# A change to a kernel

A Trainium2 kernel in raw Bass. Each change is traced through the code before it is run; then its result is given, and at the end why.

## The inputs

From the reference program:

~~~python
D_MODEL = 1024
BATCH = 1
SEQ = 512
DEPTH = 1
CHUNK = 64
N_META = 16
D_MIX = D_MODEL
HEAD_DIM = 64
LRU_WIDTH = D_MIX // 4
LRU_HEADS = LRU_WIDTH // HEAD_DIM
CONV_A = 4
LRU_C = 8.0
FOX_WIDTH = D_MIX // 2
FOX_HEADS = FOX_WIDTH // HEAD_DIM
Q_BLOCK = 128
RWKV_WIDTH = D_MIX - LRU_WIDTH - FOX_WIDTH
RWKV_HEADS = RWKV_WIDTH // HEAD_DIM
W_RANK = 64
A_RANK = 64
G_RANK = 128
V_RANK = 32
GN_EPS = 64e-5
A_COLS = 2 * LRU_WIDTH
B_COLS = 3 * FOX_WIDTH + FOX_HEADS
C_COLS = 3 * RWKV_WIDTH + W_RANK + A_RANK + G_RANK
D_IN = A_COLS + B_COLS + C_COLS
C_SPLITS = (RWKV_WIDTH, 2 * RWKV_WIDTH, 3 * RWKV_WIDTH, 3 * RWKV_WIDTH + W_RANK, 3 * RWKV_WIDTH + W_RANK + A_RANK)
D_FF = 2816
CONV_F = 3
EPS = 1e-6
DEPTH_2 = 2
GRID_W = 64
CTX_LEN = 256
A_Q_HEADS = 8
A_KV_HEADS = 2
A_GROUP = A_Q_HEADS // A_KV_HEADS
A_WINDOW = 128
A_BLOCK = 128
B_HEADS = 4
NA_ROWS = 8
NA_COLS = 16
C_CHANNELS = 256
C_CONV_WIDTH = 31
A_Q_W = A_Q_HEADS * HEAD_DIM
A_KV_W = A_KV_HEADS * HEAD_DIM
def setup_inputs(seed=0):
    out = dict(first_inputs(seed))
    for name, value in second_inputs(seed + 1).items():
        if name != "x":
            out[name + "_2"] = value
    return out
def setup_inputs(seed=0):
    import zlib
    import numpy as np
    out = dict(_drawn_inputs(seed))
    spreads = {}
    factors = {'lru_gate_a_b': 29.652,
     'lru_gate_x_b': 8.0,
     'rwkv_w_up': 8.0,
     'rwkv_ln_b': 5.088,
     'ctx_2': 7.267,
     'c_ctx_2': 2.995,
     'b_mod_2': 8.0,
     'a_sink_2': 42.024,
     'nat_bias_2': 64.0,
     'conv_b_2': 8.0,
     'conv_ln_g_2': 22.104,
     'conv_ln_b_2': 53.144}
    for name, (base, spread) in spreads.items():
        noise = np.random.default_rng([zlib.crc32(name.encode()), seed]).standard_normal(out[name].shape)
        drawn = base * np.exp(spread * noise) if base else spread * noise
        out[name] = jnp.asarray(drawn.astype(out[name].dtype))
    for name, factor in factors.items():
        out[name] = (out[name] * factor).astype(out[name].dtype)
    return out
~~~

## The kernel

This version passes the check below. Parts that the changes do not touch are left out, as marked.

~~~python
import collections
from contextlib import ExitStack
import numpy as np
import concourse.bass as bass
from concourse import mybir
F32 = mybir.dt.float32
ALU = mybir.AluOpType
ACT = mybir.ActivationFunctionType
AX = mybir.AxisListType
P = 128
D = 1024
KD = D // P
# ... lines 13 to 16 left out
HD = 64
# ... lines 18 to 22 left out
RW = 256
RW_HEADS = RW // HD
D_FF = 2816
FT = D_FF // P
CH = 16
NCH = T1 // CH
CPT = P // CH
# ... lines 30 to 48 left out
GRID_H = SEQ // GRID_W
# ... lines 50 to 55 left out
    at = NEAR_W * i - NEAR_W // 2
# ... lines 57 to 63 left out
    before = NEAR_KINDS[:NEAR_KINDS.index(i)]
    return sum(GRID_H * (b - a) for j in before for a, b in near_keys(j))
def constants():
    p = np.arange(P)
    f = np.float32
    parts = {}
    parts["ident"] = np.eye(P)
    parts["ones"] = np.ones((P, P))
    parts["fold"] = p[:, None] % 32 == np.arange(32)[None, :]
    parts["head_ones"] = (p[:, None] // HD == p[None, :] // HD)
    parts["head_mean"] = (p[:, None] % 32 // 16 == p[None, :] // HD) / 16
    parts["causal"] = np.where(p[None, :] <= p[:, None], 0, -NEG)
    same = p[:, None] // CH == p[None, :] // CH
    upper = same & (p[:, None] < p[None, :])
    upper_in = same & (p[:, None] <= p[None, :])
    lower = same & (p[:, None] > p[None, :])
# ... lines 80 to 86 stand in the diff
    parts["iota"] = np.broadcast_to(np.arange(CAP_L), (P, CAP_L))
    parts["token"] = p[:, None] + P * np.arange(NT2)[None, :]
    parts["low_half"] = (p[:, None] % HD) // CAP_C
    parts["band"] = np.concatenate([np.where(p[None, :] >= p[:, None], 0, -NEG), np.zeros((P, P + CTX)),
                                    np.where(p[None, :] <= p[:, None], 0, -NEG)], 1)
    rot = np.zeros((P, P))
    for m in range(P):
        first = (m % 32) < 16
        rot[m + 16 if first else m - 16, m] = -1.0 if first else 1.0
    parts["rot"] = rot
    n_freq = HD // 4
    inv = (f(10000.0) ** (-np.arange(n_freq, dtype=f) / f(n_freq))).astype(f)
    t = np.arange(SEQ)
# ... lines 100 to 103 left out
    parts["cos"] = np.cos(ang)
    parts["sin"] = np.sin(ang)
    masks = []
    for i, a, b in NEAR_PIECES:
        c0 = np.clip(NEAR_W * i + p % NEAR_W - NA_COLS // 2, 0, GRID_W - NA_COLS)[:, None]
        kc = np.arange(a, b)[None]
        masks.append(np.where((kc >= c0) & (kc < c0 + NA_COLS), 0, -NEG))
    parts["near_mask"] = np.concatenate(masks, 1)
    both = ("ident", "ones", "fold")
    first = [n for i, n in enumerate(parts) if i < first_only and n not in both]
    second = ["iota", "token", "low_half", "band"]
    inputs = [n for n in parts if n not in both and n not in first and n not in second]
    packed = []
    for names in (both, first, second, inputs):
        at, n = {}, 0
        for name in names:
            at[name] = (n, parts[name].shape[1])
            n += parts[name].shape[1]
        packed.append((np.ascontiguousarray(np.concatenate([np.asarray(parts[x], f) for x in names], 1)), at))
# ... lines 123 to 134 left out
    at, n = {}, 0
    for name in names:
        at[name] = n
# ... lines 138 to 160 left out
    def free(self, ins):
        ins.then_inc(self.sem, 1)
        self.n += 1
# ... lines 164 to 168 left out
class Stream:
    def __init__(self, ring, loaded, chunks, slots):
# ... lines 171 to 178 left out
        self.before, self.turn = [], []
        last = {}
        for n, s in enumerate(slots):
            self.before.append(last.get(s))
            self.turn.append(1 if s not in last else self.turn[last[s]] + 1)
# ... lines 184 to 200 left out
        for dst, src in self.ahead:
# ... lines 202 to 217 left out
def split(off, width):
    out, at = [], 0
    while at < width:
        n = min(width - at, BANK - (off + at) % BANK)
        out.append((at, n))
        at += n
    return out
def products(k, groups, evacuate, beside=None):
    nc = k.nc
    ready, free_v, free_s = k.sig["product"], k.sig["taken_v"], k.sig["taken_s"]
    places = groups[0]["places"]
    def turn(i):
        return i // 2 + 1
    with nc.Block() as block:
        @block.tensor
        def _(pe):
            for i, g in enumerate(groups):
# ... lines 235 to 250 left out
        def _(dve):
# ... lines 252 to 254 left out
            for i in range(0, len(groups), 2):
                dve.wait_ge(ready.sem, ready.of(i + 1))
                finish(steps, free_v.sem, evacuate(k, "v", i, steps))
            dve.wait_ge(free_v.sem, free_v.of((len(groups) + 1) // 2))
        @block.scalar
        def _(act):
# ... lines 261 to 263 left out
            for i in range(1, len(groups), 2):
                act.wait_ge(ready.sem, ready.of(i + 1))
                finish(steps, free_s.sem, evacuate(k, "s", i, steps))
            if len(groups) > 1:
                act.wait_ge(free_s.sem, free_s.of(len(groups) // 2))
# ... lines 269 to 271 left out
    ready.close(len(groups))
    free_v.close((len(groups) + 1) // 2)
    free_s.close(len(groups) // 2)
# ... lines 275 to 281 left out
def copy_out(k, who, out, src, scale=None, bias=None):
# ... lines 283 to 296 left out
    return nc.scalar.activation(out, src, ACT.Identity, **kw)
# ... lines 298 to 321 left out
        l, at = batch // 2, n * (batch % 2)
        dst = k.mod[:, l, at:at + n, :].rearrange("p (j b) w -> p j b w", b=2)
        src = bank[:, 2 * P:2 * P + 64].rearrange("p (b j w) -> p j b w", b=2, w=2)[:, 0:self.BATCH]
# ... lines 325 to 327 left out
def attention(k, pairs, prob, before=None):
# ... lines 329 to 334 left out
    with ExitStack() as ctx:
# ... lines 336 to 340 left out
        S = [k.psf[:, 2 * BANK * h:2 * BANK * (h + 1)] for h in range(2)]
# ... lines 342 to 346 left out
        with nc.Block() as block:
# ... lines 348 to 449 left out
            def _(act):
# ... lines 451 to 458 left out
                def copies(i):
# ... lines 460 to 464 left out
                    act.copy(probT[0:u["turn"], i % 2, 0:2 * nt, 0:u["n"]],
# ... lines 466 to 482 left out
def first_norm(k, xt, hT, dram, tables):
    nc, c1 = k.nc, k.c1
    ps = k.ps
# ... lines 486 to 492 left out
    with ExitStack() as ctx:
# ... lines 494 to 501 left out
        with nc.Block() as block:
# ... lines 503 to 518 left out
            def _(act):
# ... lines 520 to 529 left out
                for i in BY_ACT:
                    act.wait_ge(turned.sem, turned.of(2 * i + 2))
                    for j in range(4):
                        steps.free(act.activation(target(i, 1)[:, j, :], result(i, 1)[:, j, :], ACT.Identity,
# ... lines 534 to 572 left out
    for t, n, at in order:
# ... lines 574 to 579 left out
def first_block(k):
    nc = k.nc
    stream, c1 = k.stream, k.c1
    with ExitStack() as outer:
        hT = k.hT
        with ExitStack() as ctx:
            sb = k.alloc(ctx)
            OT = sb("OT", [P, 2, T1])
# ... lines 588 to 627 left out
def mixer_inputs(k, sb, hT, OT, G, bonusT, kap, bet, kti, rho, bend, kend, vv, Wend, forget):
    nc, c1, c, stream = k.nc, k.c1, k.c, k.stream
    ps = k.ps
# ... lines 631 to 649 left out
    at = 8 * T1
# ... lines 651 to 662 left out
    FORGET, FIRST_STORE = 12, 13
# ... lines 664 to 667 left out
        bank = 4 + 2 * (j % 2)
        return ps[:, bank:bank + 2, 0:HALF1]
    with nc.Block() as block:
        @block.tensor
        def _(pe):
            def project(i):
                n, j, kind, x = jobs[i]
# ... lines 675 to 679 left out
                if kind == "meta":
# ... lines 681 to 685 left out
                elif kind == "v":
# ... lines 687 to 691 left out
                else:
                    m = FOX_HEADS if kind == "forget" else P
                    lhs = (lambda c_: wf[:, c_, :]) if kind == "forget" else column_chunk(k, n, j)
                    for c_ in range(KD):
                        for h in range(2):
                            mm = pe.matmul(ps[0:m, bank + h, 0:HALF1], lhs(c_), hT[:, c_, h * HALF1:(h + 1) * HALF1],
# ... lines 698 to 701 left out
                if kind == "meta":
# ... lines 703 to 742 left out
        def _(act):
            steps = k.steps(act, "s")
            def evacuate(i):
                n, j, kind, x = jobs[i]
# ... lines 747 to 749 left out
                if kind == "mix":
                    y = act.activation(halves(pc[:, x, 1:T1 + 1]), src, ACT.Identity)
                elif kind == "xa":
                    y = act.activation(halves(xa[:, x, PAD:]), src, ACT.Identity)
                elif kind == "ya":
                    y = act.activation(halves(ya[:, x, :]), src, ACT.Gelu_apprx_tanh)
                elif kind == "forget":
                    y = act.activation(halves(f0), src[0:FOX_HEADS], ACT.Identity, bias=c1("fox_f_bias", 0)[0:FOX_HEADS])
                else:
# ... lines 759 to 762 left out
                    if kind == "meta":
                        for half in range(2):
                            b = slice(32 * half, 32 * half + N_META)
                            y = act.activation(stage[b, m % STAGES, 0:256], ps[b, bank, 0:256], ACT.Identity)
                            if half == 0:
                                steps(y)
                    elif kind == "v":
                        t = tokens[j][1]
                        y = act.activation(stage[0:t, m % STAGES, 0:256], ps[0:t, bank, 0:256], ACT.Identity)
                    else:
                        y = act.activation(halves(stage[:, m % STAGES, :]), src, ACT.Identity,
                                           scale=-HD ** -0.5 if kind == "q" else 1.0)
# ... lines 775 to 778 left out
            def store(m):
                n, j, kind, x = jobs[FIRST_STORE + m]
                if kind == "meta":
# ... lines 782 to 786 left out
                elif kind == "v":
                    t, at = tokens[j][1], SPILL_V + j * FOX_W + 256 * x
                    y = act.dma_start(k.spill[0:t, at:at + 256], stage[0:t, m % STAGES, 0:256])
                else:
                    at = (SPILL_Q if kind == "q" else SPILL_K) + x * T1
# ... lines 792 to 801 left out
            steps(act.activation(softplus[:, 1, :], softplus[:, 0, :], ACT.Identity, bias=k.one))
            act.activation(softplus[:, 2, :], softplus[:, 1, :], ACT.Ln).then_inc(logged.sem, 1)
            for i in range(len(jobs)):
# ... lines 805 to 816 left out
                elif i == 4:
                    for g in range(2):
                        read(4 + g, G[:, g, :], ACT.Identity)
# ... lines 820 to 830 left out
                elif i == FORGET:
                    act.wait_ge(forgot.sem, forgot.of(1))
                    steps(act.activation(f1, f1, ACT.Exp))
                    steps(act.activation(f2, f1, ACT.Identity, bias=k.one[0:FOX_HEADS]))
# ... lines 835 to 851 left out
        def _(dve):
            steps = k.steps(dve, "v")
            def shift(i):
# ... lines 855 to 858 left out
                steps(dve.tensor_tensor(d, pc[:, t, 0:T1], x, ALU.subtract))
# ... lines 860 to 875 left out
            dve.tensor_tensor(sg, cum[:, :, :], sg, ALU.subtract).then_inc(decays.sem, 1)
            for g in range(2):
                e = cum[:, g, CH - 1:T1:CH].unsqueeze(2).to_broadcast([P, NCH, CH])
                steps.free(dve.tensor_tensor(bend[:, g, :].rearrange("p (c t) -> p c t", t=CH), e,
                                             cum[:, g, :].rearrange("p (c t) -> p c t", t=CH), ALU.subtract))
# ... lines 881 to 893 left out
            steps(dve.tensor_copy(Wend[:, :, :], rho[:, :, CH - 1:T1:CH]))
# ... lines 895 to 933 left out
            steps(dve.tensor_tensor(f0, f0, f3, ALU.subtract))
# ... lines 935 to 970 left out
    decays.close(3)
    exps.close(4)
    for s in (squares, crossed, conved, forgot, scaled, doubled, rooted, mixed):
        s.close(1)
def delta_tiles(k, sb, OT, kap, bet, kti, rho, bend, kend, vv, Wend, modulation, decay):
    nc, c = k.nc, k.c
    ps = k.ps
    H = RW_HEADS
    NT = NTL + 1
    ns = [P] * NTL + [N_META]
    m = k.h1[:, :, :].rearrange("p a c -> p (a c)")[:, 0:5 * H * P].rearrange("p (a h t) -> p a h t", a=5, h=H)
    q = sb("pw", [P, 3, H, P])
# ... lines 983 to 990 stand in the diff
    fT = sb("fT", [P, 2, 2, CPT, HD])
    xs = sb("xs", [P, 2, 4, HD])
    made, moved, lifted, widened = (k.sig[n] for n in ("made", "moved", "lifted", "widened"))
    chained, stepped, written = (k.sig[n] for n in ("chained", "stepped", "out_taken"))
    multiplied, collected = k.sig["multiplied"], k.sig["collected"]
    MADE, CHAIN, OUT, MOD = 0, 4, 6, 7
# ... lines 997 to 1002 stand in the diff
        out = []
        def pe1(pe):
            for a, src in enumerate((kap, bend, kend, vv)):
                for g in range(2):
                    mm = pe.transpose(ps[0:n, a // 2, (a % 2) * RW + g * P:(a % 2) * RW + g * P + P], src[:, g, ts], c("ident"))
            return mm
        def tokens(e, copy, a):
            return [copy(tkn[0:n, 2 * a:2 * a + 2, :], ps[0:n, a, :].rearrange("p (a c) -> p a c", a=2))]
        out.append((pe1, lambda dve: tokens(dve, dve.tensor_copy, 0), lambda act: tokens(act, act.copy, 1)))
        def grams(kinds):
            def pe2(pe):
                for a, (l, r) in enumerate(kinds):
# ... lines 1015 to 1021 left out
        def masked(mask, dsts, bank):
            def f(dve):
                res = []
                for a, dst in enumerate(dsts):
                    for p in range(2):
                        src = ps[0:n, bank + p, a * 256:(a + 1) * 256].rearrange("p (g t) -> p g t", g=2)[:, :, 0:n]
                        mk = c(mask)[0:n, a * P:a * P + n].unsqueeze(1).to_broadcast([n, 2, n])
                        res.append(dve.tensor_tensor(m[0:n, dst, 2 * p:2 * p + 2, 0:n], src, mk, ALU.mult))
                return res
            return f
        out.append((grams(((bet, kap), (kti, kap), (bet, rho), (kti, rho))),
                    lambda dve: masked("mask_u", (0, 2), 0)(dve) + masked("mask_o", (3, 4), 2)(dve), None))
        out.append((grams(((kap, bet),)), masked("mask_l", (1,), 0), None))
        def mm4(bank, lhs, rhs):
            def f(pe):
                for h in range(H):
                    mm = pe.matmul(ps[0:n, bank, h * P:h * P + n], lhs[0:n, h, 0:n], rhs[0:n, h, 0:n], start=True, stop=True,
# ... lines 1039 to 1052 left out
        def head_cols(p, g):
            return slice(g * P + p * HD, g * P + p * HD + HD)
        def by_head(bank, col, lhs, rhs, a):
            def f(pe):
                for p in range(2):
                    for g in range(2):
                        s = head_cols(p, g)
                        mm = pe.matmul(ps[0:n, bank, col + s.start:col + s.stop], lhs[0:n, 2 * p + g, 0:n], rhs[0:n, a, s],
# ... lines 1061 to 1063 left out
        out.append((both(mm4(0, UT, U), mm4(1, U, UT)),
                    lambda dve: [dve.tensor_copy(v(U2), bank4(0)), dve.tensor_tensor(v(R), v(U), eye, ALU.add)],
                    lambda act: [act.copy(v(U2T), bank4(1))]))
        out.append((both(mm4(0, U2T, R), mm4(1, U2T, U2), mm4(2, U2, U2T)),
                    lambda dve: [dve.tensor_tensor(v(R), bank4(0), v(R), ALU.add), dve.tensor_copy(v(U), bank4(1))],
                    lambda act: [act.copy(v(UT), bank4(2))]))
        out.append((both(mm4(0, UT, R), mm4(1, U, UT)),
                    lambda dve: [dve.tensor_tensor(v(R), bank4(0), v(R), ALU.add)],
                    lambda act: [act.copy(v(U2T), bank4(1))]))
        out.append((both(mm4(0, U2T, R), by_head(1, 0, m[:, 2], tkn, 3)),
                    lambda dve: [dve.tensor_tensor(v(R), bank4(0), v(R), ALU.add)],
                    lambda act: [act.copy(w[0:n, 2, :], ps[0:n, 1, 0:RW])]))
        out.append((both(by_head(0, 0, R, tkn, 0), by_head(0, RW, R, w, 2)),
                    lambda dve: [dve.tensor_copy(w[0:n, 0:2, :], ps[0:n, 0, :].rearrange("p (a c) -> p a c", a=2))], None))
        def pe9(pe):
            for g in range(2):
                for p in range(2):
                    s, h = head_cols(p, g), 2 * p + g
                    o = ps[HD * p:HD * p + HD, 0, g * P:g * P + n]
                    pe.matmul(o, w[0:n, 0, s], m[0:n, 3, h, 0:n], start=True, stop=True, skip_group_check=True)
                    o = ps[HD * p:HD * p + HD, 1, g * P:g * P + n]
                    pe.matmul(o, tkn[0:n, 3, s], m[0:n, 4, h, 0:n], start=True, stop=False, skip_group_check=True)
                    mm = pe.matmul(o, w[0:n, 1, s], m[0:n, 3, h, 0:n], start=False, stop=True, skip_group_check=True)
            return mm
# ... lines 1088 to 1116 stand in the diff
    at = lambda t, s: S * t + s + 1
    shared = [(t, s) for t in range(NT) for s in range(S) if lists[t][s][2]]
    at_act = lambda t, s: sum(x <= (t, s) for x in shared)
    chunks = lambda t: range(CPT * t, CPT * t + ns[t] // CH) if 0 <= t < NT else ()
    slots = []
    for t in range(NT + 1):
        for s in range(S):
            link = CPT * (t - 1) + s
            slots.append((t if t < NT else None, s, link if link in chunks(t - 1) else None))
    rows = sb("rows", [P, 2 * P])
    BATCH, BATCHES = modulation.BATCH, modulation.batches
    copied, folded = k.sig["copied"], k.sig["folded"]
    with nc.Block() as block:
        @block.tensor
        def _(pe):
# ... lines 1132 to 1141 left out
            def link(i):
                t, ch = i // CPT, i % CPT
                it = t % 2
                pe.wait_ge(stepped.sem, stepped.of(i + 1))
                if ch == 0:
# ... lines 1147 to 1150 left out
                for p in range(2):
                    b = slice(HD * p, HD * p + HD)
                    for g in range(2):
                        if i + 1 < NCH:
                            mm = pe.matmul(ps[b, CHAIN + i % 2, g * HD:(g + 1) * HD], aT[b, it, g, ch, :], xs[b, g, i % 4, :],
# ... lines 1156 to 1158 left out
                for p in range(2):
                    b = slice(HD * p, HD * p + HD)
                    for g in range(2):
                        mm = pe.matmul(ps[b, OUT, g * P + ch * CH:g * P + ch * CH + CH], xs[b, g, i % 4, :],
                                       gT[b, it, g, ch * CH:ch * CH + CH], start=True, stop=True, skip_group_check=True)
                if i + 1 in (CPT * (t + 1), NCH):
# ... lines 1165 to 1183 left out
        def _(dve):
# ... lines 1185 to 1189 left out
            for n, (t, s, i) in enumerate(slots):
# ... lines 1191 to 1195 left out
                if i is not None:
                    u, ch = i // CPT, i % CPT
                    if i + 1 < NCH:
                        dve.wait_ge(chained.sem, chained.of(i + 1))
                        dve.tensor_tensor(xs[:, :, (i + 1) % 4, :], ps[:, CHAIN + i % 2, 0:2 * HD].rearrange("p (g j) -> p g j", g=2),
                                          fT[:, u % 2, :, ch, :], ALU.add).then_inc(stepped.sem, 1)
                    if i + 1 in (CPT * (u + 1), NCH):
# ... lines 1203 to 1205 left out
                                          hT_[:, u % 2, :, 0:m_], ALU.add).then_inc(written.sem, 1)
                batch, j = divmod(n, BATCH + 1)
                if batch < BATCHES and j == BATCH:
                    dve.wait_ge(folded.sem, folded.of(batch + 1))
                    modulation.collect(dve, batch, ps[:, MOD, :]).then_inc(collected.sem, 1)
            dve.wait_ge(written.sem, written.of(NT))
            dve.wait_ge(collected.sem, collected.of(BATCHES))
        @block.scalar
        def _(act):
            steps = k.steps(act, "s")
            def expand(t):
                n = ns[t]
                if t >= 1:
# ... lines 1219 to 1226 stand in the diff
            steps.tell(copied.sem)
            for n, (t, s, i) in enumerate(slots):
                if t is not None and lists[t][s][2]:
                    act.wait_ge(made.sem, made.of(at(t, s)))
                    for x in lists[t][s][2](act):
                        steps.free(x)
                    steps.tell(lifted.sem)
                batch, j = divmod(n, BATCH + 1)
                if batch < BATCHES and j == BATCH - 1:
                    act.wait_ge(multiplied.sem, multiplied.of(BATCH * (batch + 1)))
                    if batch:
                        act.wait_ge(folded.sem, folded.of(batch))
                    act.copy(rows[:, :], ps[:, MOD, 0:2 * P]).then_inc(copied.sem, 1)
# ... lines 1240 to 1261 left out
def group_norm(k, sb, OT, bonusT, G):
    nc, c, c1, ps = k.nc, k.c, k.c1, k.ps
# ... lines 1264 to 1270 left out
    with nc.Block() as block:
        @block.tensor
        def _(pe):
# ... lines 1274 to 1286 left out
            for g in range(2):
                for h in range(2):
                    b = slice(32 * (2 * g + h), 32 * (2 * g + h) + 32)
# ... lines 1290 to 1326 left out
def log1p_fix(dve, steps, z, w, lnw, tmp):
    steps(dve.tensor_scalar(tmp, w, -1.0, None, ALU.add))
    steps(dve.tensor_tensor(tmp, z, tmp, ALU.subtract))
# ... lines 1330 to 1332 left out
def forgetting(k, qT, kT, v, decay, mixT):
# ... lines 1334 to 1336 left out
        at, n = place[t]
# ... lines 1338 to 1342 left out
    for t in reversed(range(5)):
        at, n = place[t]
        width = at + n
        for hp in range(FOX_HEADS // 2):
            heads = [slice(HD * h, HD * h + HD) for h in range(2)]
            pairs.append(dict(n=n, width=width, sink=None, turn=P if t else N_META, before=None if hp else forbid(t),
                              scores=[[(0, qT[b, hp, at:at + n], kT[b, hp, 0:width])] for b in heads],
                              adds=[[(0, decay[0:n, 2 * hp + h, 0:width])] for h in range(2)],
                              tiles=[(place[s][0], slice(0, place[s][1])) for s in range(t + 1)],
# ... lines 1352 to 1357 left out
def mix_out(k, sb, mixT, OT, hT):
    nc, c, c1, ps, psf, stream = k.nc, k.c, k.c1, k.ps, k.psf, k.stream
# ... lines 1360 to 1363 left out
    lhs = lambda c_, at, n: (mixT[:, c_, at:at + n] if c_ < 6 else OT[:, c_ - 6, at:at + n])
# ... lines 1365 to 1383 left out
    with nc.Block() as block:
        @block.tensor
        def _(pe):
            def project(e):
# ... lines 1388 to 1390 left out
                for half in range(2):
                    for c_ in range(KD):
                        mm = pe.matmul(ps[0:n, bank_of(e) + half, :], lhs(c_, at, n), weights(half, c_), start=c_ == 0,
# ... lines 1394 to 1409 left out
            for half in range(2):
                for c_ in range(KD):
                    q = 32 * (c_ % 4)
                    mm = pe.matmul(ps[q:q + 32, 6 + half, :], lhs(c_, 0, 32), weights(half, c_), start=c_ < 4, stop=c_ >= 4,
# ... lines 1414 to 1432 left out
        def _(act):
# ... lines 1434 to 1439 left out
            def norm(e):
# ... lines 1441 to 1448 left out
                act.activation(un[0:n, e % 2, :], y[0:n, j, :], ACT.Identity, scale=ssq[0:n, 1, e:e + 1]).then_inc(normed.sem, 1)
            def move(e):
                at, n, j = tiles[e]
                act.wait_ge(turned.sem, turned.of(e + 1))
                for i in range(4):
                    steps.free(act.activation(hT[:, 4 + i, at:at + n], ps[:, turned_bank(e) + 1, i * P:i * P + n], ACT.Identity,
                                              scale=c1("norm_ffn_pre", 4 + i)))
                steps.tell(moved_s.sem)
            steps(act.activation(eps[:, :], k.one, ACT.Identity, scale=RMS_EPS))
            act.wait_ge(made.sem, made.of(1))
            steps.free(act.copy(part[:, :, :], ps[:, 6:8, :]))
# ... lines 1460 to 1520 left out
def feed_down(k, sb, actT):
    nc, c, ps, psf, stream = k.nc, k.c, k.ps, k.psf, k.stream
# ... lines 1523 to 1544 left out
    with nc.Block() as block:
# ... lines 1546 to 1596 left out
        def _(act):
# ... lines 1598 to 1603 left out
            def norm(t):
# ... lines 1605 to 1607 left out
                act.activation(u[:, t, :], y[:, t, :], ACT.Identity, scale=rstd[:, t:t + 1],
                               bias=shift[:, t:t + 1]).then_inc(normed.sem, 1)
            def move(t):
                act.wait_ge(turned.sem, turned.of(turns.index(t) + 1))
                w = int(t >= NTL)
                for c_ in range(4, KD):
                    steps.free(act.activation(uT[:, c_, P * t:P * t + P], ps[:, bank_of[t] + 1, (c_ - 4) * P:(c_ - 3) * P],
                                              ACT.Identity, scale=mod[:, KD + c_, w:w + 1], bias=mod[:, c_, w:w + 1]))
                steps.tell(moved_s.sem)
            steps.free(act.activation(eps[:, 0:1], k.one, ACT.Identity, scale=RMS_EPS))
            steps(act.activation(eps[:, 1:2], k.one, ACT.Identity, scale=LN_EPS))
# ... lines 1619 to 1693 left out
def feed_up(k, sb, hT, actT):
# ... lines 1695 to 1701 left out
    with nc.Block() as block:
# ... lines 1703 to 1719 left out
        def _(act):
# ... lines 1721 to 1725 left out
            for j in range(FT):
# ... lines 1727 to 1729 left out
                for gv in range(2):
                    b = 4 * (j % 2) + 2 * gv
                    steps.free(act.copy(halves(raw[:, j % 2, gv, :]), k.ps[:, b:b + 2, 0:HALF]))
# ... lines 1733 to 1774 left out
        at = {n: (const2, v) for n, v in CONSTS[2][1].items()}
        first, k.at = k.c, at
# ... lines 1777 to 1788 left out
def norm_tiles(k, nt, x, residual=None, summed=None, to_next=None, store=None, keep=None, back=None):
# ... lines 1790 to 1801 left out
    with ExitStack() as ctx:
# ... lines 1803 to 1814 left out
        with nc.Block() as block:
# ... lines 1816 to 1842 left out
            def _(dve):
# ... lines 1844 to 1868 left out
                for t in range(nt + 1):
# ... lines 1870 to 1872 left out
                    if s >= 0:
                        if first:
                            r = inverse(0, s, rooted)
                            steps(dve.scalar_tensor_tensor(x[:, s, :], sum_of(s), mv[:, 0, s, 0:1], gb[:, 0, :], ALU.subtract,
# ... lines 1877 to 1901 left out
            def _(act):
                steps = k.steps(act, "s")
                for t in range(nt + 2):
# ... lines 1905 to 1912 left out
                    if to_next and 0 <= t - 1 < nt:
                        s = t - 1
                        act.wait_ge(shifted.sem, shifted.of(s + 1))
                        act.activation(u[:, s, :], x[:, s, :], ACT.Identity, scale=rstd[:, 1, s:s + 1],
                                       bias=shift[:, s:s + 1]).then_inc(normed.sem, 1)
                    if to_next and t >= 2:
                        s = t - 2
                        act.wait_ge(made.sem, made.of(s + 1))
                        for c_ in range(KD // 2 if s >= nt - TAIL else 0, KD):
                            steps.free(act.activation(*turned_of(s, c_), ACT.Identity,
# ... lines 1923 to 1953 left out
def last_norm(k, nt, x, total, gb, placed):
    nc, sg = k.nc, k.sig
    ready, totalled, meant, rooted, normed, stored, loads = (sg[n] for n in ("product", "squared", "meant", "rooted", "normed", "stored", "load"))
    with ExitStack() as ctx:
# ... lines 1958 to 1962 left out
        with nc.Block() as block:
# ... lines 1964 to 1973 left out
            def _(act):
                steps = k.steps(act, "s")
                steps(act.activation(eps[:, :], k.one, ACT.Identity, scale=LN_EPS))
                steps(act.activation(rstd[:, 0:1], eps[:, :], ACT.Sqrt))
                for t in range(nt):
                    r = rstd[:, t:t + 1]
                    act.wait_ge(ready.sem, ready.of(t + 1))
                    act.activation(x[:, t, :], sum_of(t), ACT.Identity, accum_out=mean[:, t:t + 1]).then_inc(totalled.sem, 1)
# ... lines 1982 to 2116 left out
def project2(k, sb, uT, nq, qa, ka, qb, kb, va, vb, cin, pad, z, zt, raw, bias, vt, tmp):
    nc, c, c2, stream = k.nc, k.c, k.c2, k.stream
    ps, psf = k.ps, k.psf
# ... lines 2120 to 2128 left out
    scale = -HD ** -0.5
# ... lines 2130 to 2140 left out
    with nc.Block() as block:
        @block.tensor
        def _(pe):
            def project(i):
                n, j, dst, size, kind = jobs[i]
# ... lines 2146 to 2150 left out
                if kind == "tokens":
# ... lines 2152 to 2208 left out
        def _(act):
            steps = k.steps(act, "s")
            def evacuate(i):
                n, j, dst, size, kind = jobs[i]
                bank = 2 * (i % 2)
                act.wait_ge(ready.sem, ready.of(i + 1))
                if kind == "tokens":
                    x = act.activation(dst, ps[:, bank, 0:dst.shape[1]], ACT.Identity)
                elif kind in ("near", "near_q"):
                    half = size // 2
                    parts = []
                    for h in range(2):
                        r0, n_rows = h * half // GRID_W, min(half, SEQ - h * half) // GRID_W
                        src = ps[:, bank + h, 0:n_rows * GRID_W]
                        parts += (near_queries if kind == "near_q" else near_keys_of)(dst[:, 0:SEQ], src, r0, r0 + n_rows)
                    if size > SEQ:
                        parts.append((dst[:, SEQ:size], ps[:, bank + 1, SEQ - half:half]))
                    for out, src in parts[:-1]:
                        steps.free(act.activation(out, src, ACT.Identity, scale=scale if kind == "near_q" else 1.0))
                    steps.join()
                    x = act.activation(*parts[-1], ACT.Identity, scale=scale if kind == "near_q" else 1.0)
                else:
                    half = size // 2
                    out, src = dst[:, 0:size].rearrange("p (h t) -> p h t", h=2), ps[:, bank:bank + 2, 0:half]
                    if kind == "gate":
                        x = act.activation(out, src, ACT.Sigmoid)
                    else:
                        x = act.activation(out, src, ACT.Identity, scale=1.0 if kind is None else kind)
# ... lines 2237 to 2252 left out
        def _(dve):
# ... lines 2254 to 2290 left out
            for t in range(ntq):
                steps.free(dve.tensor_scalar(zt[:, t, :], zp[:, t, :], mv[:, t, 0:1], rstd[:, t:t + 1], ALU.subtract, ALU.mult))
# ... lines 2293 to 2301 left out
            for _, lo, hi in NEAR_PIECES:
# ... lines 2303 to 2305 left out
                steps.free(dve.tensor_tensor(out, mask, src, ALU.subtract))
# ... lines 2307 to 2330 left out
def mixers(k, sb, ntq, qa, ka, qb, kb, va, vb, mixT, bias, prob):
# ... lines 2332 to 2335 left out
    tile = lambda w: slice(P * w, P * w + P)
    ctx = slice(SEQ, T2)
# ... lines 2338 to 2340 left out
    for t in range(ntq):
        if t < NTL:
            w0, w1 = max(0, t - 1), min(NTL - 1, t + 1)
            near = slice(P * w0, P * (t + 1))
            pieces, order = [near, ctx], list(range(w0, t + 1)) + [NTL, NTL + 1]
            if w1 > t:
                pieces.append(tile(w1))
                order.append(w1)
# ... lines 2349 to 2352 left out
        tiles = [(P * i, slice(0, P)) for i in range(len(order))]
        starts = [sum(x.stop - x.start for x in pieces[:i]) for i in range(len(pieces))]
        heads = [slice(HD * h, HD * h + HD) for h in range(2)]
        for g in range(4):
            pairs.append(dict(n=P, width=width, sink=nsink[:, :, g], turn=P, tiles=tiles,
# ... lines 2358 to 2360 left out
        for hp in range(2):
            mine = lambda i, h: vb[:, i, P * hp + HD * h:P * hp + HD * h + HD]
            if t >= NTL:
                pairs.append(dict(n=P, width=CTX, sink=None, turn=P, tiles=[(0, slice(0, P)), (P, slice(0, P))],
# ... lines 2365 to 2367 left out
            wide = [GRID_H * (hi - lo) for lo, hi in near_keys(t)]
            edge = {0: slice(0, HD), NTL: slice(HD, P)}
            keys = [(t + i, edge.get(t + i, slice(0, P))) for i in range(2)]
            lo, near = near_place(t), sum(wide)
            pieces = [(at, slice(P * (m % NTL) + x.start, P * (m % NTL) + x.stop)) for at, (m, x) in zip((0, wide[0]), keys)]
            if pieces[0][1].stop == pieces[1][1].start:
                pieces = [(0, slice(pieces[0][1].start, pieces[1][1].stop))]
            pieces.append((near, ctx))
            tiles = [(0, keys[0][1]), (near - P, keys[1][1])] + [(near + P * i, slice(0, P)) for i in range(2)]
            values = [[mine(m % NTL, h)[x] for m, x in keys] + [mine(NTL + i, h) for i in range(2)] for h in range(2)]
            pairs.append(dict(n=P, width=near + CTX, sink=None, turn=P, tiles=tiles, values=values,
# ... lines 2379 to 2382 left out
def project_out(k, mixT, z, ntq):
    chunks = [k.stream.take() for _ in range(N_OUT2)]
    ready = k.sig["product"]
    def products_(pe, t, half, bank):
# ... lines 2387 to 2393 left out
        for c_ in range(KD):
            w = k.stream.slot(pair[c_ // 4]).rearrange("p (k c) -> p k c", k=4)
            lhs = mixT[:, c_, P * t:P * t + P] if c_ < 6 else z[:, c_ - 6, conv_column(t):conv_column(t) + P]
            mm = pe.matmul(bank, lhs, w[:, c_ % 4, :], start=c_ == 0, stop=c_ == KD - 1)
# ... lines 2398 to 2400 left out
def experts(k, sb, l, x, mod, ntq, moe, u, uT):
    nc, c, c2 = k.nc, k.c, k.c2
    ps, psf = k.ps, k.psf
# ... lines 2404 to 2454 left out
    with nc.Block() as block:
        @block.tensor
        def _(pe):
            def listing(n, m, at, lhs, lo, tiles, cols, first=0):
                for t in range(tiles):
                    mm = pe.matmul(ps[first:first + m, MISC + 1, at:at + cols], lhs(t), table[:, lo + t, n, 3 - cols:3],
# ... lines 2461 to 2482 left out
            def turn_latents(n):
# ... lines 2484 to 2486 left out
                for ch in range(KD):
                    mm = pe.transpose(psf[:, MISC * BANK + ch * P:MISC * BANK + (ch + 1) * P], rows[:, 0, ch * P:(ch + 1) * P],
                                      c("ident"))
                mm.then_inc(xs_turned.sem, 1)
            def turn_context(n):
                for ch in range(KD):
                    mm = pe.transpose(ps[:, CU, ch * HD:(ch + 1) * HD], rows[0:HD, 1, ch * P:(ch + 1) * P],
                                      c("ident")[0:HD, 0:HD])
                mm.then_inc(xs_turned.sem, 1)
            def gather(n):
                pe.wait_ge(choice.sem, choice.of(n + 1))
                for ch in range(KD):
                    for t in range(NTL):
                        mm = pe.matmul(psf[:, UB * BANK + ch * P:UB * BANK + (ch + 1) * P], u[:, t, ch * P:(ch + 1) * P],
# ... lines 2501 to 2603 left out
        def _(dve):
# ... lines 2605 to 2636 left out
            def take_sources(n):
# ... lines 2638 to 2644 left out
                for par in range(2):
                    b = slice(HD * par, HD * par + HD)
                    steps.free(dve.tensor_copy(gates[b, n, 0:1], got[b, par:par + 1]))
                steps.tell(indexed.sem)
            def take_targets(n):
# ... lines 2650 to 2654 left out
                for par in range(2):
                    b = slice(HD * par, HD * par + HD)
                    steps.free(dve.tensor_copy(gates[b, n, 1:2], got[b, 5 + par:6 + par]))
                steps.tell(weighed.sem)
            def modulate(n):
                dve.wait_ge(xs_turned.sem, xs_turned.of(PARTS * n + 1))
                for ch in range(KD):
                    at = MISC * BANK + ch * P
                    steps.free(dve.tensor_scalar(xsL[:, ch, :, :].rearrange("p a s -> p (a s)"), psf[:, at:at + P],
                                                 mod[:, 4 * KD + ch, 0:1], mod[:, 3 * KD + ch, 0:1], ALU.mult, ALU.add))
# ... lines 2665 to 2725 left out
        def _(act):
            steps = k.steps(act, "s")
            def modulate(n):
                dst, m, part, bank = (xsC, HD, 1, CU) if G else (xsL, P, 0, UB)
                act.wait_ge(xs_turned.sem, xs_turned.of(PARTS * (n + 1)))
                for ch in range(KD):
                    at = bank * BANK + ch * m
                    steps.free(act.activation(dst[:, ch, :, :].rearrange("p a s -> p (a s)"), psf[:, at:at + m], ACT.Identity,
                                              scale=mod[:, 4 * KD + ch, part:part + 1], bias=mod[:, 3 * KD + ch, part:part + 1]))
                steps.tell(xs_.sem)
            modulate(0)
            for n in range(PAIRS):
# ... lines 2738 to 2741 left out
                if not G or n == LAST:
                    act.wait_ge(gtr.sem, gtr.of(1 if G else n + 1))
                    steps.free(act.copy(gtL[:, gate_place(n), :, :], ps[:, MISC, :].rearrange("p (t q) -> p t q", t=NTL)))
                    if C:
                        steps.free(act.copy(gtC[:, :, :, :], ps[:, MISC + 1, :].rearrange("p (t h q) -> p t h q", t=2, h=2)))
                    steps.tell(gts.sem)
                act.wait_ge(htr.sem, htr.of(PARTS * n + 1))
                act.copy(htL[:, :, :], psf[:, GB * BANK:(GB + 2) * BANK].rearrange("p (k s) -> p k s", k=KD)).then_inc(hts.sem, 1)
                if C:
                    act.wait_ge(htr.sem, htr.of(PARTS * n + 2))
                    act.copy(htC[:, :, :], ps[:, CG, :].rearrange("p (k s) -> p k s", k=4)).then_inc(hts.sem, 1)
# ... lines 2753 to 2756 left out
        if G:
            @block.gpsimd
            def _(pool):
# ... lines 2760 to 2767 left out
                def sum_up(n):
                    for par in range(2):
                        b = slice(HD * par, HD * par + HD)
# ... lines 2771 to 2817 left out
def route(k, sb, spare, uT, aff, pos, ntq, x, mod, moe, growL, growC):
    nc, c, c2 = k.nc, k.c, k.c2
    made, moved, low = k.sig["made"], k.sig["moved"], k.sig["low"]
    ps = k.ps
    nx = sb("nx", [P, NT2])
    BOTH = 32 + N_EXP if ntq > NTL else N_EXP
    affT, work, one = (x[0:BOTH, 0:SEQ] for x in spare[0:3])
    best = sb("best", [BOTH, 8])
    places = [(t, slice(0, N_EXP), P * t) for t in range(NTL)] + [(t, slice(32, BOTH), P * (t - NTL)) for t in range(NTL, ntq)]
    diag = spare[3][:, :].rearrange("p (i a q) -> p i a q", i=2, a=4)
# ... lines 2828 to 2835 left out
    halved, part = k.sig["halved"], spare[4]
    half = ntq * P // 2
    with nc.Block() as block:
# ... lines 2839 to 2869 left out
        def _(act):
            steps = k.steps(act, "s")
            def gate_row(i):
# ... lines 2873 to 2875 left out
                for q in range(4):
                    g = 5 * KD + 4 * h + q
                    steps.free(act.activation(diag[:, i % 2, q, :], c("ident"), ACT.Identity, scale=mod[:, g, w:w + 1]))
# ... lines 2879 to 2881 left out
            act.copy(part[:, 0:half], ps[:, 0, 0:half]).then_inc(halved.sem, 1)
# ... lines 2883 to 2888 left out
            for i in range(len(row_jobs)):
                act.wait_ge(row_made.sem, row_made.of(i + 1))
                dst, src = row_of(i)
                if row_jobs[i][0] == 0:
                    steps.free(act.copy(dst, src))
                else:
                    for q in range(CAP_C * row_jobs[i][1], P, 2 * CAP_C):
                        steps.free(act.copy(dst[q:q + CAP_C, :], src[q:q + CAP_C, :]))
            act.wait_ge(made.sem, made.of(2))
            for t in range(ntq):
                steps.free(act.activation(moe[:, t, :], x[:, t, :], ACT.Identity, scale=ALPHA))
            steps.join()
        @block.vector
        def _(dve):
# ... lines 2903 to 2914 left out
            steps.free(dve.tensor_tensor(A, lg, b, ALU.subtract))
# ... lines 2916 to 2957 left out
    at = RING + sum(LENT[:l])
    return list(range(at, at + LENT[l]))
def slot_order(count, whole, moe_at):
# ... lines 2961 to 2963 left out
    for n in range(whole, count):
        for l, at in enumerate(moe_at):
# ... lines 2966 to 2969 left out
        slots.append(turn[0])
        turn.rotate(-1)
    return slots
def parts_of(*sizes):
    out, at = [], 0
    for n in sizes:
        out.append(slice(at, at + n))
        at += n + -n % 8
    return out
def program(nc, dram, out):
    k = Kernel()
    k.nc, k.dram, k.out = nc, dram, out
    with ExitStack() as ctx:
# ... lines 2983 to 2991 left out
        k.ps = ctx.enter_context(nc.psum_tensor("ps", [P, 8, BANK], F32))
# ... lines 2993 to 2995 left out
        def steps(eng, who):
            done[who].eng = eng
            return done[who]
        k.steps = steps
# ... lines 3000 to 3005 left out
        for l in range(LAYERS):
            chunks += w2[l * LAYER_CHUNKS:(l + 1) * LAYER_CHUNKS]
            k.moe_at.append(len(chunks))
# ... lines 3009 to 3027 left out
        both = sb("both", [P, max(hT.stop, tokens.stop)])
# ... lines 3029 to 3033 left out
        at = {**{n: (const, x) for n, x in CONSTS[0][1].items()}, **{n: (const1, x) for n, x in CONSTS[1][1].items()}}
# ... lines 3035 to 3064 left out
def lay_out(i):
# ... lines 3066 to 3095 left out
    order = np.arange(A_WIDTH).reshape(2, 4, HD).transpose(1, 0, 2).reshape(-1)
    w2, cols2, rows2 = [], [], []
    for l in range(LAYERS):
# ... lines 3099 to 3102 left out
        w2.append(np.concatenate([column_chunks(w_in2)[[0, 1, 2, 3, 4, 5, 7, 6]], row_chunks(w_out2)]))
# ... lines 3104 to 3107 left out
        cols2.append(np.concatenate([cc[n] for n in COLS2], 1))
        rows2.append(np.stack([a[n][l] for n in ("ln1_g_2", "ln1_b_2", "ln2_g_2", "ln2_b_2")]))
    rq, cq = np.arange(P) // NEAR_W, np.arange(P) % NEAR_W
    pieces = []
    for i, lo, hi in NEAR_PIECES:
        dr = np.arange(GRID_H)[None] - rq[:, None] + GRID_H - 1
        dc = np.clip(np.arange(lo, hi)[None] - NEAR_W * i - cq[:, None], 1 - NA_COLS, NA_COLS - 1) + NA_COLS - 1
# ... lines 3115 to 3117 left out
    sent.update(w2=np.concatenate(w2), w_mod=np.concatenate([column_chunks(w) for w in a["w_mod_2"]]), cols2=np.stack(cols2), rows2=np.stack(rows2), bias=bias,
                ctx=a["ctx_2"][0].reshape(2, P, D).transpose(1, 0, 2),
                w_exp=expert_chunks(a["w_gate_2"], a["w_up_2"], a["w_down_2"]))
# ... lines 3121 to 3134 left out
~~~

## The check

Each version is built for the chip and then run in the instruction-level simulator with its race detector on. The run must end, and the outputs must be finite and agree with the reference within bounds. A version can fail by a data race, a semaphore race, a deadlock, NaN or inf, wrong values, a read of memory that it has not written, or a refusal by the build. The simulator fills memory that was never written with NaN and refuses most reads of bytes that still belong to an earlier tile.

## Change 1, to the kernel above

~~~diff
--- before.py
+++ after.py
@@ -80,7 +80,7 @@
     parts["mask_u"] = np.concatenate([-1.0 * upper, 1.0 * upper], 1)
     parts["mask_o"] = np.concatenate([-1.0 * upper_in, 1.0 * upper_in], 1)
     parts["mask_l"] = -1.0 * lower
-    parts["chunk_of"] = (p[:, None] // CH == np.arange(CPT)[None, :])
+    parts["side"] = (p[:, None] // CH % 4 == np.arange(4)[None, :])
     parts["eye_head"] = (p[:, None] % HD == np.arange(HD)[None, :])
     parts["scan_keep"] = np.broadcast_to(np.arange(T1) % CH != 0, (P, T1))
     first_only = len(parts)
@@ -983,8 +983,9 @@
     tkn = sb("tok", [P, 4, RW])
     w = sb("tk", [P, 3, RW])
     spare = k.stream.ring[:, RING // 2:RING, :].rearrange("p s c -> p (s c)")
-    n_ex, n_a = 3 * CPT * RW, 2 * 2 * CPT * HD
-    ex = spare[:, 0:n_ex].rearrange("p (a c h) -> p a c h", a=3, c=CPT)
+    n_ex, n_a = 3 * 4 * RW, 2 * 2 * CPT * HD
+    ex = spare[:, 0:n_ex].rearrange("p (a c h) -> p a c h", a=3, c=4)
+    FOUR = 4 * CH
     aT = spare[:, n_ex:n_ex + n_a].rearrange("p (n g c j) -> p n g c j", n=2, g=2, c=CPT)
     gT = sb("gT", [P, 2, 2, P])
     hT_ = sb("hT_", [P, 2, 2, P])
@@ -997,6 +998,7 @@
     def steps_of(t):
         n, it = ns[t], t % 2
         nc_ = n // CH
+        groups, sides = -(-n // FOUR), min(nc_, 4)
         ts = slice(P * t, P * t + n)
         def hp(x, g, p):
             return x[HD * p:HD * p + HD, g, ts]
@@ -1088,29 +1090,33 @@
         both_g = lambda bank: ps[:, bank, 0:2 * P].rearrange("p (g t) -> p g t", g=2)[:, :, 0:n]
         def dv9(dve):
             return [dve.tensor_tensor(gT[:, it, :, 0:n], both_g(0), rho[:, :, ts], ALU.add)] + [
-                dve.tensor_scalar(ex[0:n, 2, ch, :], w[0:n, 1, :], c("chunk_of")[0:n, ch:ch + 1], -1.0, ALU.mult, ALU.mult)
-                for ch in range(nc_)]
+                dve.tensor_scalar(ex[0:n, 2, x, :], w[0:n, 1, :], c("side")[0:n, x:x + 1], -1.0, ALU.mult, ALU.mult)
+                for x in range(sides)]
         out.append((pe9, dv9, lambda act: [act.copy(hT_[:, it, :, 0:n], both_g(1))]))
         def pe10(pe):
+            wide = sides * HD
             for g in range(2):
-                for p in range(2):
-                    s = head_cols(p, g)
-                    o = ps[HD * p:HD * p + HD, g, 0:nc_ * HD]
-                    pe.matmul(o, w[0:n, 0, s], ex[0:n, 0, 0:nc_, s], start=True, stop=True, skip_group_check=True)
-                    o = ps[HD * p:HD * p + HD, 2 + g, 0:nc_ * HD]
-                    pe.matmul(o, tkn[0:n, 2, s], ex[0:n, 1, 0:nc_, s], start=True, stop=False, skip_group_check=True)
-                    mm = pe.matmul(o, tkn[0:n, 1, s], ex[0:n, 2, 0:nc_, s], start=False, stop=True, skip_group_check=True)
+                for lhs, kind, bank, start, stop in ((w[:, 0], 0, 0, True, True), (tkn[:, 2], 1, 2, True, False),
+                                                   (tkn[:, 1], 2, 2, False, True)):
+                    for p in range(2):
+                        s = head_cols(p, g)
+                        for r in range(groups):
+                            b = slice(FOUR * r, min(FOUR * r + FOUR, n))
+                            mm = pe.matmul(ps[HD * p:HD * p + HD, bank + r, 256 * g:256 * g + wide], lhs[b, s], ex[b, kind, 0:sides, s],
+                                           start=start, stop=stop, skip_group_check=True)
             return mm
-        by_chunk = lambda bank: ps[:, bank, 0:nc_ * HD].rearrange("p (c j) -> p c j", j=HD)
+        by_four = lambda bank, g: ps[:, bank:bank + groups, 256 * g:256 * g + sides * HD]
+        fours_of = lambda x: x.rearrange("p (r c) j -> p r (c j)", c=sides)
         def dv10(dve):
             steps = k.v_steps
             for g in range(2):
                 d_ = Wend[:, g, CPT * t:CPT * t + nc_].unsqueeze(2).to_broadcast([P, nc_, HD])
                 e_ = c("eye_head").unsqueeze(1).to_broadcast([P, nc_, HD])
-                steps(dve.tensor_tensor(aT[:, it, g, 0:nc_, :], d_, e_, ALU.mult))
-                steps.free(dve.tensor_tensor(aT[:, it, g, 0:nc_, :], aT[:, it, g, 0:nc_, :], by_chunk(g), ALU.subtract))
+                a_ = aT[:, it, g, 0:nc_, :]
+                steps(dve.tensor_tensor(a_, d_, e_, ALU.mult))
+                steps.free(dve.tensor_tensor(fours_of(a_), fours_of(a_), by_four(0, g), ALU.subtract))
             return []
-        out.append((pe10, dv10, lambda act: [act.copy(fT[:, it, g, 0:nc_, :], by_chunk(2 + g)) for g in range(2)]))
+        out.append((pe10, dv10, lambda act: [act.copy(fours_of(fT[:, it, g, 0:nc_, :]), by_four(2, g)) for g in range(2)]))
         return out
     lists = [steps_of(t) for t in range(NT)]
     S = len(lists[0])
@@ -1219,8 +1225,8 @@
                     act.wait_ge(made.sem, made.of(at(t - 1, S - 1)))
                 act.wait_ge(moved.sem, moved.of(at(t, 0)))
                 for a, src in enumerate((tkn[0:n, 1, :], tkn[0:n, 3, :])):
-                    for ch in range(n // CH):
-                        steps.free(act.activation(ex[0:n, a, ch, :], src, ACT.Identity, scale=c("chunk_of")[0:n, ch:ch + 1]))
+                    for x in range(min(n // CH, 4)):
+                        steps.free(act.activation(ex[0:n, a, x, :], src, ACT.Identity, scale=c("side")[0:n, x:x + 1]))
                 steps.tell(widened.sem)
             act.wait_ge(stepped.sem, stepped.of(1))
             steps.free(act.activation(k.cond[:, :, :], k.cond[:, :, :], ACT.Silu))
~~~

### Trace

1. Hunks in order.
- Constants: `chunk_of` [128, 8] becomes `side` [128, 4], 1 where `p // 16 % 4 == x`.
- `ex` shrinks from 3·8·256 to 3·4·256 floats; `aT` starts at offset 3072 of `spare`; `FOUR = 64`.
- `groups`, `sides`: (2, 4) for n = 128, (1, 1) for the last tile n = 16.
- `dv9`: writes `ex[0:n, 2, x]` for x < sides.
- `pe10`: contraction over 64 partitions `b`, output in `ps[64p:64p+64, bank + r, 256g : 256g + wide]`, banks 0..3; loop order g, kind, p, r.
- `dv10` and the ScalarE copy read through `by_four` and `fours_of`.
- `expand`: writes `ex[0:n, a, x]` for x < 4.
No semaphore or wait is added or removed.

2. Is the arithmetic the same? Old: chunk ch sums over all 128 tokens with a mask keeping tokens 16ch..16ch+15. New: group r sums tokens 64r..64r+63, and side x keeps those with `p // 16 % 4 == x`, that is chunk 4r + x. For r = 0, x = 0: tokens 0..15. For r = 1, x = 2: tokens 96..111, chunk 6. For n = 16: b = 0:16, side 0, chunk 0. The sums match.

3. Do the readers find chunk 4r + x? The writer puts it in bank `bank + r`, columns 256g + 64x. `by_four(0, g)` is `ps[:, 0:2, 256g:256g+256]`, shape [128, 2, 256]. `fours_of(a_)` of [128, 8, 64] with c = 4 gives [128, 2, 256], chunk index r·4 + c. The (c j) merge is contiguous in `aT` and `fT`, whose last two dims are (CPT, HD). For n = 16 both sides are [128, 1, 64]. Shapes and order agree.

4. Is every byte of `ex` written before its read? `pe10` reads `ex[b, kind, 0:sides, s]`. Kinds 0 and 1 come from `expand` with `min(n // CH, 4)` = sides, kind 2 from `dv9` over `range(sides)`, all on partitions 0:n, which cover b. In PSUM, p = 0, 1 cover 128 partitions and r covers each bank that is read. Nothing unwritten is read. The printed code holds no other use of `chunk_of`; omitted lines are unseen. `aT` moves inside the old footprint of `ex` plus `aT`, so space only falls.

5. Do accumulation groups clear each other's bits? The Trainium skill, "PSUM — Partial Sum Buffer", states that a start matmul clears the written bits of the whole bank on the quadrants it writes, not the data. For g = 0: kind 1 starts in bank 2 and 3 for p = 0 (quadrants 0, 1) and p = 1 (quadrants 2, 3), columns 0:256. Kind 2 then accumulates into the same four places, with no start in banks 2, 3 in between. For g = 1: kind 0 starts clear bits of banks 0, 1, where g = 0 is complete. Kind 1 starts clear bits of banks 2, 3 after the g = 0 groups have closed; their data stay. Kind 2 adds on columns 256:512. Each open group is alone in its bank × quadrants, so the sums are intact.

6. Are the operands legal? `lhs[b, s]` is [64, 64] and `ex[b, ...]` is [64, 4, 64], both starting at partition 64r; the output starts at 64p and is 256 columns, inside one bank. The Trainium skill, "TensorE: Matmul & The Clock Gate", allows tile positions at 0/32/64/96 that match the operand starts: (64r, 64p) does. The printed `link` matmuls use `aT[b, ...]` and `xs[b, ...]` at partitions 0 and 64 with output `ps[b, ...]`, the same tile size. Legal.

7. Do two row tiles write one bank? The PSUM page cited in step 5 warns that different row tiles may not access one bank at the same time, while column tiles may. Within `pe10`, row tile r = 0 writes banks 0 and 2 only, r = 1 banks 1 and 3 only. Sequence for g = 0, kind 0: (p0, r0, bank 0), (p0, r1, bank 1), (p1, r0, bank 0), (p1, r1, bank 1). Bank 0 sees row 0 alone, bank 1 row 64 alone; the same holds for kinds 1, 2 with banks 2, 3 and for g = 1. The index `bank + r` closes this inside the step.

8. The TensorE neighbours. The step before, `pe9`, wrote banks 0 and 1 with rows 0:n; the step after is `pe1` of the next tile, transposes into banks 0, 1. `pe10` reads `ex[:, 2]`, written by `dv9` after `pe9` completed, so its correctness in the old code already needed a wait on `moved`, which follows `made` of `pe9`. The next `pe1` overwrites banks that `dv10` reads and needs the same chain. Those wait lines are left out (1132 to 1141). The interleaved `link` matmuls write banks CHAIN + i % 2 = 4, 5 and OUT = 6, and the modulation uses bank 7, disjoint from 0..3.

9. Do VectorE and ScalarE meet in a bank? `dv10` reads `by_four(0, g)`, banks 0 and 1. ScalarE reads `by_four(2, g)`, banks 2 and 3. The old split was the same set: banks g and 2 + g. ScalarE reads after `act.wait_ge(made.sem, made.of(at(t, s)))`. `made` hangs on the returned `mm`, the last matmul (g = 1, kind 2, p = 1, r = groups − 1). The TensorE page states that matmuls end in program order even across row tiles, so that one increment covers all 24 matmuls (12 for n = 16).

10. Same-engine hazards in `dv10`. `steps(...)` orders the multiply into `a_` before the subtract that reads it; g = 0 and g = 1 touch different slices of `aT`. The subtract takes one PSUM input and one SBUF input at partition 0. Unchanged in structure and closed by the `steps` call.

11. Overwrite of `ex` by the next tile. `expand(t)` holds `act.wait_ge(made.sem, made.of(at(t - 1, S - 1)))`, the completion of the previous `pe10`; `dv9` of tile t follows `made` of a later matmul. S stays the same, as no `out.append` is added or removed.

12. Do instruction counts enter any wait? `expand` now frees 8 activations in place of 16 and ends in `steps.tell(widened.sem)`, one signal per call. `dv9` returns 5 items in place of 9; ScalarE's printed loop frees each item and tells once per step. The VectorE counterpart (1191 to 1195) is left out. No printed wait value depends on the number of chunks expanded.

13. Weighing. Values, coverage, written bits and bank split all close on printed lines. The riskiest new access is the pair of row tiles at partitions 0 and 64 issued back to back, closed by `ps[HD * p:HD * p + HD, bank + r, ...]`, which gives each row tile its own bank. Second is the two g groups sharing a bank, closed by g being the outer loop. The remaining doubt lies in omitted wait lines. The version is expected to pass.

Verdict before the run: it passes the check (chance of passing: 88 in 100).

### Result

The version passed the check.

## Why change 1 passed

A near version failed with a data race:

~~~text
PsumBankConflict: PSUM bank conflict (core 0): DVE READ(ps) and the earlier Activation READ(ps) both use PSUM bank 0, partitions 0-31, and nothing orders them: the earlier instruction is Activation instruction #110 and engine DVE is only synchronized with Activation instructions through #108.
Prior Instruction I-2985 : ACT TensorCopy out=[dt.float32@fT_25_set+512:[[2048, 128], [1, 512]]] in=[dt.float32@ps_set+384:[[4096, 128], [512, 4], [1, 128]]]  update:S[steps_s]++1
[cut]
~~~

From that version to this one (the hunks that bear on the fault; 5 others are left out):

~~~diff
--- before.py
+++ after.py
@@ -1097,15 +1097,15 @@
             wide = sides * HD
             for g in range(2):
-                for lhs, kind, at, start, stop in ((w[:, 0], 0, g, True, True), (tkn[:, 2], 1, 2 + g, True, False),
-                                                   (tkn[:, 1], 2, 2 + g, False, True)):
+                for lhs, kind, bank, start, stop in ((w[:, 0], 0, 0, True, True), (tkn[:, 2], 1, 2, True, False),
+                                                   (tkn[:, 1], 2, 2, False, True)):
                     for p in range(2):
                         s = head_cols(p, g)
                         for r in range(groups):
-                            b = slice(PAIR * r, min(PAIR * r + PAIR, n))
-                            mm = pe.matmul(ps[HD * p:HD * p + HD, r, P * at:P * at + wide], lhs[b, s], ex[b, kind, 0:sides, s],
+                            b = slice(FOUR * r, min(FOUR * r + FOUR, n))
+                            mm = pe.matmul(ps[HD * p:HD * p + HD, bank + r, 256 * g:256 * g + wide], lhs[b, s], ex[b, kind, 0:sides, s],
                                            start=start, stop=stop, skip_group_check=True)
             return mm
-        by_pair = lambda at: ps[:, 0:groups, P * at:P * at + sides * HD]
-        pairs_of = lambda x: x.rearrange("p (r c) j -> p r (c j)", c=sides)
+        by_four = lambda bank, g: ps[:, bank:bank + groups, 256 * g:256 * g + sides * HD]
+        fours_of = lambda x: x.rearrange("p (r c) j -> p r (c j)", c=sides)
         def dv10(dve):
             steps = k.v_steps
~~~

The tightest place was the last step of `steps_of`, where VectorE (`dv10`) and ScalarE (the copy into `fT`) both read PSUM once `pe10` is done, with no printed wait between them. The Trainium skill, "PSUM — Partial Sum Buffer", states the rule: two engines on one bank × quadrant at the same time collide, read against read included, even on disjoint columns.

The writer `ps[HD * p:HD * p + HD, bank + r, ...]` and the reader `by_four` keep it right. With `groups` = 2, `by_four(0, g)` gives VectorE banks 0 and 1, and `by_four(2, g)` gives ScalarE banks 2 and 3.

The near version had four row groups of 32 tokens, used `r` alone as the bank and separated results by column `P * at`. `by_pair` is `ps[:, 0:groups, ...]`, so both engines read banks 0 to 3. The message shows I-2985 copying into `fT` from offset 384 with `[512, 4], [1, 128]`: four banks, columns 384 to 511, which is `by_pair(2 + g)` for g = 1. The DVE read is not named and is likely `by_pair(g)` in `dv10`. Message and skill page agree. The pass itself is a simulator result; the chip is not run.

The trace in hindsight. Step 9 decided it: `dv10` reads banks 0 and 1, ScalarE reads banks 2 and 3, the split that the near version lacked. Step 13 ranked row tiles sharing a bank as the first risk and did not list this split among its two riskiest.



Steps 4, 8 and 12 rested on left-out lines: no other use of `chunk_of`, the TensorE waits around `pe10`, and the VectorE handling of the list from `dv9`. The result settles these three for the simulator. Steps 5 and 7 rest on the skill pages; their behaviour on the chip is not run.

To carry over. When a change repacks matmul results over PSUM banks and two engines evacuate them after the same signal, list the banks each engine's read touches and confirm that no bank × quadrant appears in both lists; separate columns are not enough.
